# A change to a kernel

A Trainium2 kernel in raw Bass. Each change is traced through the code before it is run; then its result is given, and at the end why.

## The inputs

From the reference program:

~~~python
D_MODEL = 1024
BATCH = 1
SEQ = 1024
DEPTH = 2
GRID_W = 64
CTX_LEN = 256
EPS = 1e-6
ROPE_THETA = 10000.0
Q_BLOCK = 128
MIX_HALF = D_MODEL // 2
A_HEAD_DIM = 64
A_HEADS = MIX_HALF // A_HEAD_DIM
A_KV_HEADS = A_HEADS // 4
A_GROUP = A_HEADS // A_KV_HEADS
B_NOPE_DIM = 64
B_ROPE_DIM = 32
B_V_DIM = 64
B_HEADS = MIX_HALF // B_V_DIM
B_Q_RANK = D_MODEL // 4
B_KV_RANK = D_MODEL // 8
C_WIDTH = MIX_HALF
C_ORDER = 2
C_SHORT_K = 3
C_POS_EMB = 33
C_FILTER_HIDDEN = 64
C_DECAY_TARGET = 1e-2
C_DECAY_FRAC_SHORT = 0.3
C_DECAY_FRAC_LONG = 1.5
D_INNER = MIX_HALF
D_HEAD_DIM = 64
D_HEADS = D_INNER // D_HEAD_DIM
D_GROUPS = 2
D_STATE = 128
D_CONV_K = 3
D_CHUNK = 128
FF_HIDDEN = 4 * D_MODEL
A_SCALE = A_HEAD_DIM ** -0.5
B_SCALE = (B_NOPE_DIM + B_ROPE_DIM) ** -0.5
EVEN_KV_SIZES = (A_KV_HEADS * A_HEAD_DIM, A_KV_HEADS * A_HEAD_DIM, B_KV_RANK, B_ROPE_DIM)
EVEN_Q_SIZES = (A_HEADS * A_HEAD_DIM, B_Q_RANK)
EVEN_KV_COLS = sum(EVEN_KV_SIZES)
ODD_Z = D_INNER
~~~

The reference program's inputs, by name, type and shape:

~~~text
x: float32 [1, 1024, 1024]
c: float32 [1, 1024]
ctx: float32 [1, 256, 1024]
c_ctx: float32 [1024]
ada_w: float32 [2, 1024, 6144]
ada_b: float32 [2, 6144]
norm_g: float32 [2, 4, 1024]
ff_w1: float32 [2, 1024, 4096]
ff_w2: float32 [2, 4096, 1024]
at_w_in: float32 [1, 1024, 1184]
at_w_out: float32 [1, 1024, 1024]
ga_q_norm: float32 [1, 64]
ga_k_norm: float32 [1, 64]
ml_q_norm: float32 [1, 256]
ml_kv_norm: float32 [1, 128]
ml_w_q_up: float32 [1, 256, 768]
ml_w_kv_up: float32 [1, 128, 1024]
lc_w_in: float32 [1, 1024, 3088]
lc_w_out: float32 [1, 1024, 1024]
hy_short_w: float32 [1, 3, 1536]
hy_short_b: float32 [1, 1536]
hy_w1: float32 [1, 33, 64]
hy_b1: float32 [1, 64]
hy_w2: float32 [1, 64, 64]
hy_b2: float32 [1, 64]
hy_w3: float32 [1, 64, 2048]
hy_freq: float32 [1, 64]
hy_skip: float32 [1, 2, 512]
mb_conv_w: float32 [1, 3, 1024]
mb_conv_b: float32 [1, 1024]
mb_a_log: float32 [1, 2, 8]
mb_dt_bias: float32 [1, 2, 8]
mb_d_skip: float32 [1, 8]
mb_norm: float32 [1, 512]
~~~

## The kernel

This version passes the check below. Parts that the changes do not touch are left out, as marked.

~~~python
from contextlib import ExitStack, contextmanager
import math
import numpy as np
import concourse.bass as bass
from concourse import mybir
F32 = mybir.dt.float32
F32R = mybir.dt.float32r
ACT = mybir.ActivationFunctionType
ALU = mybir.AluOpType
AX = mybir.AxisListType
P = 128
D = 1024
KT = D // P
LAT, CTX = 1024, 256
TOK = LAT + CTX
CHUNKS = [(0, 512), (512, 512), (1024, 256)]
# ... lines 17 to 21 left out
BANK = 512
# ... lines 23 to 38 left out
FOLD = LAT // 2
# ... lines 40 to 46 left out
HALF = FOLD // 2
STAGES = []
def tile(nc, mem, name, shape, side="left", dtype=F32):
    return mem.enter_context(nc.sbuf_tensor(name, shape, dtype, side=side, allow_name_mangling=True))
def tile_r(nc, mem, name, shape, side="left"):
    return tile(nc, mem, name, shape, side, F32R)
@contextmanager
def stage(nc, names, also=()):
    STAGES.append(names)
    sems = [nc.alloc_semaphore(f"{n}_{len(STAGES)}") for n in names.split()]
    with ExitStack() as mem:
        yield mem, sems
    nc.clear_and_free_semaphores(sems + list(also))
    nc.all_engine_barrier(sem_only=True)
def vec(g, name, i=0, n=1):
    at = VEC[name][0] + i
    return g.vec[:, at:at + n]
# ... lines 64 to 66 left out
class Modulation:
    SLOTS = 3
    def __init__(self, nc, g, d, mem, sems, pieces, banks):
        self.g, self.w_in, self.order, self.banks = g, sems[:3], pieces, banks
        self.sel_in, self.made, self.copied, self.turned, self.biased, self.folded = sems[3:]
# ... lines 72 to 89 left out
        s, bank = i % self.SLOTS, self.banks[i % len(self.banks)]
# ... lines 91 to 133 left out
def opening(nc, g, d):
    RING, NEEDED = 4, 4
    spans = CHUNKS
    C = len(spans)
# ... lines 138 to 140 left out
    with stage(nc, names) as (mem, sems):
        cond_in, ones_in, vectors_in = sems[:3]
        x_in = sems[3:6]
        cond_ready, gain_ready, squared, used, logged, rstd, scaled, rounded, split, w_first = sems[6:16]
# ... lines 145 to 148 left out
        rs = tile(nc, mem, "rstd_x", [P, TOK])
        mod = lambda part, k, c: g.mod[:, 0, part, k, stream[c]:stream[c] + 1]
        AFTER = {6: 4, 9: 5, 12: 6, 15: 7, 18: 8, 21: 9}
        with nc.Block() as block:
            @block.sync
            def _(sp):
                def load_x(c):
                    a, n = spans[c]
                    sp.dma_start(x[:, :, a:a + n], d["x"][:, :, a:a + n]).then_inc(x_in[c], 16)
                sp.dma_start(g.cond[:], d["cond"]).then_inc(cond_in, 16)
                sp.dma_start(g.ones[:], d["ones"]).then_inc(ones_in, 16)
                load_x(0)
                ada.load(sp, 0)
                ada.load_selector(sp)
                sp.dma_start(g.vec[:], d["vec"]).then_inc(vectors_in, 16)
                sp.dma_start(g.ident[:], d["ident"]).then_inc(vectors_in, 16)
                for i in range(1, NEEDED):
                    ada.load(sp, i)
                load_x(1)
                load_x(2)
                for i in range(NEEDED, A):
                    ada.load(sp, i)
                for t in range(2):
                    sp.dma_start(g.first_raw[:, t], d["w_qk"][t]).then_inc(w_first, 16)
                sp.wait_ge(w_first, 32)
# ... lines 174 to 240 left out
            def _(dve):
# ... lines 242 to 247 left out
                LAG = 2
# ... lines 249 to 271 left out
    def __init__(self, nc, mem, sems, product, after, shape=(KT, P), own=None, made=0, brought=0, turn=0):
        self.raw_in, (self.rounded, self.split) = sems[:2], sems[2:]
        self.product, self.after = product, after
# ... lines 275 to 312 left out
def project_attention(nc, g, d, sc):
    TILES = 5
    units = [(t, a, n) for t in range(TILES) for a, n in CHUNKS]
    U = len(units)
    C = len(CHUNKS)
    names = "raw_in0 raw_in1 w_rounded w_split tabs_in product raw_out squared meaned logged rstd normed rotated halves roped res_rounded res_split stored0 stored1"
    names += " ada_in0 ada_in1 ada_in2 sel_in made copied turned biased folded"
    PIECES = (3, 0)
# ... lines 321 to 472 left out
def project_low(nc, g, d, sc, q_low, kv_low, up):
    C = len(CHUNKS)
    PIECES = (3, 0, 1, 2)
# ... lines 476 to 500 left out
            def _(sp):
                for t in range(2):
                    ring.load(sp, t, d["w_low"][:, PIECES[t]])
                for dst, src in ((up.cos[:], "cos_b"), (up.sin[:], "sin_b")):
                    sp.dma_start(dst, d[src]).then_inc(tabs_in, 16)
                for t in range(2, 4):
                    ring.load(sp, t, d["w_low"][:, PIECES[t]])
                for dst, src in ((up.wv, "w_v_up"), (up.wk, "w_k_up"), (up.wq, "w_q_up")):
                    sp.dma_start(dst[:], d[src]).then_inc(up_in, 16)
                sp.wait_ge(key_split, C)
                sp.dma_start(sc.kr_hi, key_hi[rows, :].bitcast(F32)).then_inc(key_stored, 16)
                sp.dma_start(sc.kr_lo, key_lo[rows, :].bitcast(F32)).then_inc(key_stored, 16)
                for j in range(KTILES):
                    sp.wait_ge(v_out, j + 1)
                    sp.dma_start(sc.v_a[:, j, :], vt[:, j % 2, :]).then_inc(v_stored[j % 2], 16)
                sp.wait_ge(up_in, 48)
                sp.wait_ge(key_stored, 32)
                for s in range(2):
                    sp.wait_ge(v_stored[s], 16 * (KTILES // 2))
# ... lines 520 to 632 left out
def project_up(nc, g, d, sc, q_low, kv_low, up):
# ... lines 634 to 640 left out
    kept = area[:].rearrange("p x s k n -> p (x s k n)")
# ... lines 642 to 648 left out
    C, BANKS, SLOTS, VS, RANKS = len(CHUNKS), 5, 3, 2, 8
    units = [(t, kind, i, a, n) for t, (kind, i) in enumerate(TILES) for a, n in CHUNKS]
# ... lines 651 to 657 left out
    for u, (t, kind, i, a, n) in enumerate(units):
# ... lines 659 to 676 left out
    with stage(nc, names) as (mem, sems):
        pair_in, leading_in, product, v_out, v_stored, rounded, turned, added, split = sems[:9]
# ... lines 679 to 688 left out
        with nc.Block() as block:
            @block.sync
            def _(sp):
# ... lines 692 to 708 left out
                for t in range(HERE):
                    sp.wait_ge(split, tile_split[t])
                    store(t)
                    if t < len(other):
                        dst, part = other[t]
# ... lines 714 to 767 left out
            def _(act):
                for j in range(KTILES):
                    act.wait_ge(product, j + 1)
                    act.activation(vres[:, j // VS, j % VS, :], g.ps[:, j % BANKS, :], ACT.Copy).then_inc(v_out, 1)
                def round_turned(u):
                    t, kind, i, a, n = units[u]
                    act.wait_ge(added, added_of[u])
                    act.activation(hi[t % SLOTS][:, a:a + n], res[:, added_of[u] % 2, 0:n], ACT.Copy).then_inc(rounded, 1)
                for u, (t, kind, i, a, n) in enumerate(units):
                    if t >= SLOTS and a == 0:
                        act.wait_ge(stored[t % SLOTS], stored_by[t - SLOTS])
                    if kind != "rope":
                        act.wait_ge(product, bank_of[u] + 1)
                        act.activation(hi[t % SLOTS][:, a:a + n], g.ps[:, bank_of[u] % BANKS, 0:n], ACT.Copy, scale=B_SCALE if kind == "nope" else 1.0).then_inc(rounded, 1)
                    if u and units[u - 1][1] == "rope":
                        round_turned(u - 1)
                    if u == ROWS_AFTER:
                        act.wait_ge(rowed, 1)
                        act.activation(heads.max_rows[:, 0, :], area[0:8, 0:P], ACT.Copy).then_inc(row_copied, 1)
# ... lines 787 to 816 left out
            def _(pool):
                for u, (t, kind, i, a, n) in enumerate(units):
                    if kind != "rope":
                        continue
                    r = added_of[u]
                    pool.wait_ge(turned, turned_of[u])
                    if r > 2:
                        pool.wait_ge(split, split_no[[w for w in range(U) if added_of[w] == r - 2 and units[w][1] == "rope"][0]])
                    pool.tensor_tensor(res[:, r % 2, 0:n], t1[:, r % 2, 0:n], t2[:, r % 2, 0:n], ALU.add).then_inc(added, 1)
def attention(nc, g, sc, out, w_next):
    PAIRS, RING, LAG, WIDE, CYCLE = 8, 5, 2, 512, 22
    BLOCKS = ((0, 512, 0, KTILES), (512, 512, 0, KTILES), (1024, 256, LAT // P, KTILES))
    B = len(BLOCKS)
    units = [(pair, b) for pair in range(PAIRS) for b in range(B)]
# ... lines 831 to 835 left out
    T_BANKS, S_BANK, V_BANK, ROW_BANK, SUM_BANK = (0, 1, 6), 2, 5, 7, 7
# ... lines 837 to 849 left out
        u, at = pair * B, pair * CYCLE
# ... lines 851 to 875 left out
    with stage(nc, names) as (mem, sems):
        w_in, w_rounded, w_split, late_stored, sems = *sems[:4], sems[4:]
# ... lines 878 to 889 left out
        with nc.Block() as block:
# ... lines 891 to 965 left out
            def _(pe):
                def scores_of(i):
# ... lines 968 to 974 left out
                    for h in range(2):
# ... lines 976 to 978 left out
                        dst = g.ps[:, T_BANKS[(2 * i + h) % 3], 0:nq]
# ... lines 980 to 1059 left out
            def _(act):
# ... lines 1061 to 1066 left out
                def exponents(i):
                    u, kt = slots[i]
                    nq = BLOCKS[units[u][1]][1]
                    if i >= RING:
                        act.wait_ge(valued, i - RING + 1)
                        act.wait_ge(added, added_by[i - RING + 1] if i - RING in first else added_by[i - RING])
                    for h in range(2):
                        act.wait_ge(scored, 2 * i + h + 1)
                        act.activation(pt[:, i % RING, h, 0:nq], g.ps[:, T_BANKS[(2 * i + h) % 3], 0:nq], ACT.Exp).then_inc(exped, 1)
# ... lines 1076 to 1129 left out
            def _(pool):
                for i, (u, kt) in enumerate(slots):
                    lo = BLOCKS[units[u][1]][2]
                    nq = BLOCKS[units[u][1]][1]
                    if kt == lo:
                        continue
                    pool.wait_ge(exped, 2 * i + 2)
                    if kt == lo + 1 and u >= 2:
                        pool.wait_ge(spread, u - 1)
                    total = acc[:, u % 2, :, 0:nq]
                    if kt > lo + 1:
                        pool.wait_ge(added, added_by[i] - 1)
                    old = total if kt > lo + 1 else pt[:, (i - 1) % RING, :, 0:nq]
                    pool.tensor_tensor(total, old, pt[:, i % RING, :, 0:nq], ALU.add).then_inc(added, 1)
def out_and_mlp(nc, g, src, w_out, w_ff, x_from, x_mid, x_to, layer, norm_to, tokens, ring, w_next=None, next_to=None, narrow_next=None, w_after=()):
    EIGHTHS, PIECES, HT, BANKS, TURNS, RING, SLOTS = 8, 8, 4, 6, 3, 3, 3
    SUM_OUT, SUM_X = 6, 7
    spans = chunks_of(tokens)
    C = len(spans)
    stream = [0 if a < LAT else 1 for a, n in spans]
    steps = [(c, None, t) for c in range(C) for t in range(KT)] + [(c, e, j) for c in range(C) for e in range(EIGHTHS) for j in range(PIECES)]
    NEXT, LAST = 12 if norm_to else 0, len(steps)
    steps = steps + [(None, "next", t) for t in range(NEXT)]
    N = len(steps)
    units = [(i, half) for i, (c, e, j) in enumerate(steps) for half in range(1 if e is None or (c is not None and j < HT) else 2)]
    unit_of = {x: u for u, x in enumerate(units)}
    through = [unit_of.get((i, 1), unit_of[i, 0]) + 1 for i in range(N)]
# ... lines 1157 to 1164 left out
    def at_step(c, e, j):
        return KT * C + (c * EIGHTHS + e) * PIECES + j
    JOBS = 2 * C
    chunk = [q % C for q in range(JOBS)]
# ... lines 1169 to 1174 stand in the diff
        where.setdefault(step, []).append(what)
    free = 0
    for q in range(JOBS):
        host = None if q < C or q == JOBS - 1 else chunk[q] + 1
        wide = 2 if host is not None and spans[host][1] < BANK else 1
        if q < C:
            spread = KT * q + KT + (q > 0)
            gate = spread if q == 0 else max(free, at_step(0, 0, 2))
            spread = gate if q == 0 else gate - 2
        else:
# ... lines 1185 to 1188 left out
            gate = spread + 2
        def beat(k):
            return k // 2 if q == 0 or beside_next[q] else wide * k
        put(spread_out_at, spread, q)
        put(root_out_at, spread + (q > 0), q)
# ... lines 1194 to 1200 stand in the diff
        if norms[q]:
            begin = last + 3
            put(spread_x_at, begin - 1, q)
            put(root_x_at, begin - (q == 0), q)
            for k in range(KT):
                at = begin + (k // 4 if q == 0 or beside_next[q] else wide * k)
                put(scale_at, at, (q, k))
                put(shift_at, at, (q, k))
                put(split_at, begin + (k + 2) // 4 if q == 0 or beside_next[q] else at + 2, (q, k))
            free = at + 3
# ... lines 1211 to 1223 stand in the diff
            w_lo.append(tile_r(nc, mem, "w_low", [P, KT, P])[:])
        raw = ring.raw if ring.raw is not None else [tile(nc, mem, "w_raw", [P, KT, P])[:] for _ in range(2)]
        MADE, BROUGHT = ring.made, ring.brought
        hid_hi, hid_lo = tile_r(nc, mem, "hid_high", [P, HT, BANK]), tile_r(nc, mem, "hid_low", [P, HT, BANK])
        hidden = tile(nc, mem, "hid_relu_and_square", [P, 4, BANK])
        relu, square = hidden[:, 0:2, :], hidden[:, 2:4, :]
        sq_out, sq_x = tile(nc, mem, "square_out", [P, 2, BANK]), tile(nc, mem, "square_x", [P, 2, BANK])
        acc_out, acc_x = tile(nc, mem, "squares_then_rstd_of_out", [P, 2, BANK]), tile(nc, mem, "squares_then_rstd_of_x", [P, BANK])
# ... lines 1232 to 1247 left out
        def loads_by(i):
            return 16 * len(range(BROUGHT + (i - BROUGHT) % 2, i + 1, 2))
        def of_chunk(q, k):
            a, n = spans[chunk[q]]
# ... lines 1252 to 1258 stand in the diff
        def source_no(c, k):
            return k + 1 if c == 0 else KT + (C - 1) * k + c
        def mod(which, part, q, k):
            s = stream[chunk[q]]
            return g.mod[:, which[0], part, k, s:s + 1]
        with nc.Block() as block:
            @block.sync
            def _(sp):
# ... lines 1267 to 1271 left out
                    sp.dma_start(raw[i % 2], piece(i)).then_inc(w_in[i % 2], 16)
                def load_x(q, k):
                    v = KT * (q - 1) + k
                    a, n = spans[chunk[q]]
# ... lines 1276 to 1289 stand in the diff
                        sp.dma_start(dst[:, k, a:a + n], out[:, k, a:a + n]).then_inc(x_stored[half], 16)
                for i in range(max(3, BROUGHT + 1)):
                    load_weights(i)
                for i in range(END):
# ... lines 1294 to 1302 left out
                    if 0 <= t < NEXT:
                        sp.wait_ge(convolved, t + 1)
                        sp.dma_start(next_to[:, t, :], next_res[:, t % 2, :]).then_inc(next_stored[t % 2], 16)
# ... lines 1306 to 1312 stand in the diff
            def _(pe):
                def bank_for(u):
                    if u >= BANKS:
# ... lines 1316 to 1321 left out
                        elif what == "next":
                            pe.wait_ge(next_out, count)
                        else:
                            pe.wait_ge(down_free, count)
                    return g.ps[:, u % BANKS, :]
# ... lines 1327 to 1336 stand in the diff
                        if q:
                            pe.wait_ge(scaled, KT * q)
                        pe.matmul(g.ps[:, SUM_X, 0:n], g.ones[:], acc_x[:, 0:n], start=True, stop=True).then_inc(spread_x, 1)
# ... lines 1340 to 1363 left out
                def down_units(i):
# ... lines 1365 to 1367 left out
                    order = [(0, range(HT)), (1, range(HT))]
                    if j == HT:
                        pe.wait_ge(hid_split, (c * EIGHTHS + e) * HT + HT - 1)
                        order = [(0, range(HT - 1)), (1, range(HT - 1)), (0, (HT - 1,)), (1, (HT - 1,))]
# ... lines 1372 to 1507 left out
            def _(dve):
# ... lines 1509 to 1517 left out
                def split_norm(q, k):
# ... lines 1519 to 1521 left out
                    dve.scalar_tensor_tensor(out=low[:, k, b:b + m], in0=turn[:, v % TURNS, 0:m], scalar=mod(norms[q], norms[q][2], q, k),
                                             in1=high[:, k, b:b + m], op0=ALU.add, op1=ALU.subtract).then_inc(split, 1)
                def gate_out(q, k):
                    b, m = spans[chunk[q]]
                    if k == 0:
# ... lines 1527 to 1533 stand in the diff
                        elif k == 0:
                            dve.wait_ge(x_first, 16 * KT)
                        dve.wait_ge(gated, KT * q + k + 1)
                        dve.tensor_tensor(out[:, k, b:b + m], out[:, k, b:b + m], x_tile(q, k), ALU.add).then_inc(x_added, 1)
# ... lines 1538 to 1565 left out
                for i in range(END):
# ... lines 1567 to 1591 left out
                    elif i < N and e is not None:
                        for half in range(2):
# ... lines 1594 to 1597 left out
                            if e == 0:
                                dve.tensor_copy(out[:, m, a:a + n], g.ps[:, u % BANKS, 0:n]).then_inc(down_free, 1)
                            else:
                                dve.tensor_tensor(out[:, m, a:a + n], out[:, m, a:a + n], g.ps[:, u % BANKS, 0:n], ALU.add).then_inc(down_free, 1)
            @block.gpsimd
# ... lines 1603 to 1609 stand in the diff
                    if k > 1:
                        pool.wait_ge(added_out, v)
                    pool.tensor_tensor(acc_out[:, q % 2, 0:n], acc_out[:, q % 2, 0:n], sq_out[:, v % 2, 0:n], ALU.add).then_inc(added_out, 1)
                for i in range(END):
# ... lines 1614 to 1619 stand in the diff
                            pool.wait_ge(x_in[v % RING], 16 * (v // RING + 1))
                            pool.wait_ge(gated, KT * q + k + 1)
                            pool.tensor_tensor(out[:, k, b:b + m], out[:, k, b:b + m], x_tile(q, k), ALU.add).then_inc(x_added, 1)
                    for q, k in square_x_at.get(i, ()):
# ... lines 1624 to 1632 left out
def project_mamba(nc, g, d, high, low, xbc, gate, dt, adt, f):
    TILES, Z_TILES, BANKS = 8, 4, 4
    units = [(t, a, n) for t in range(TILES) for a, n in CHUNKS]
    zunits = [(t, a, n) for t in range(Z_TILES) for a, n in CHUNKS[:2]]
    U, C = len(units), len(CHUNKS)
    WIDE = LAT + CTX + 4
# ... lines 1639 to 1663 left out
            def _(sp):
                for t in range(TILES + Z_TILES):
                    ring.load(sp, t, d["w_xbc"][t] if t < TILES else d["w_z"][t - TILES])
                    if t == 2:
                        for copy in range(2):
                            sp.dma_start(w1[0:33, copy, :], d["hy_w1"]).then_inc(loaded, 16)
                            sp.dma_start(w2[first, copy, :], d["hy_w2"]).then_inc(loaded, 16)
                    if t == TILES:
                        sp.wait_ge(conv, TILES - 1)
                        sp.dma_start(zt[0:33], d["positions"]).then_inc(positions_in, 16)
# ... lines 1674 to 1827 left out
def scan_states(nc, g, d, xbc, dt, adt, out, f):
    CH, H, HD, G = P, 8, 64, 2
    LATC, NC = LAT // CH, TOK // CH
    fwd = list(range(LATC, NC)) + list(range(LATC))
    bwd = list(range(NC - 1, LATC - 1, -1)) + list(range(LATC - 1, -1, -1))
    units = [(dr, c) for pair in zip(fwd, bwd) for dr, c in enumerate(pair)]
    U = len(units)
    ys = [u for u, (dr, c) in enumerate(units) if c < LATC]
    Y = {u: i for i, u in enumerate(ys)}
    first_y = {}
    for u in ys:
        first_y.setdefault(units[u][1], u)
# ... lines 1840 to 1871 stand in the diff
        dec = tile(nc, mem, "decay_source", [P, 2, NC, H])
        whole = tile(nc, mem, "decay_chunk", [P, NC, 2, H])
        au = tile(nc, mem, "adt_spread", [P, 2, H, CH])
# ... lines 1875 to 1883 left out
        ACS, OFF, SEG, GRAM, STATE, Y_BANK = 0, 1, 2, 4, 5, 6
        acs_ps, off_ps = (g.ps[:, x, :].rearrange("p (j l) -> p j l", l=CH) for x in (ACS, OFF))
        seg_ps = g.ps[:, SEG:SEG + 2, :].rearrange("p b (h l) -> p (b h) l", l=CH)
        by_head = lambda ap, shape: ap.unsqueeze(2).to_broadcast(shape)
        NY = len(ys)
        SMALL = NC * H
# ... lines 1890 to 1895 stand in the diff
                sp.dma_start(f.decay_sin[:], d["decay_sin"]).then_inc(decays_in, 16)
# ... lines 1897 to 1902 stand in the diff
                        pe.matmul(g.ps[:, STATE, dr * SMALL:(dr + 1) * SMALL].rearrange("p (c h) -> p c h", h=H), strict[:, dr, :], adt[:, :, 8 * dr:8 * dr + 8], start=True, stop=True)
                    pe.matmul(g.ps[:, STATE, 2 * SMALL:4 * SMALL], g.ones[:], adt[:].rearrange("p c h -> p (c h)"), start=True, stop=True).then_inc(small, 1)
                def running_sums(i):
                    dr, c = units[ys[i]]
                    pe.wait_ge(spread, H * (i + 1))
                    if i >= 1:
                        pe.wait_ge(acs_read, i)
                    for b in range(2):
                        mm = pe.matmul(acs_ps[64 * b:64 * b + 64], g.ones[:, 0:64], au[:, i % 2, b:H:2, :], start=True, stop=True)
                    mm.then_inc(sums, 1)
                    if i >= 1:
                        pe.wait_ge(seg_exp, i)
                    for b in range(2):
                        mm = pe.matmul(g.ps[:, SEG + b, :], strict[:, dr, :], au[:, i % 2, 4 * b:4 * b + 4, :].rearrange("p h l -> p (h l)"), start=True, stop=True)
# ... lines 1917 to 1922 stand in the diff
                    for grp in range(G):
                        mm = pe.matmul(g.ps[:, STATE, grp * 256:(grp + 1) * 256], bt[:, c, grp * P:(grp + 1) * P],
                                       xw[:, u % 2, 4 * grp:4 * grp + 4, :].rearrange("p h x -> p (h x)"), start=True, stop=True)
                    mm.then_inc(state_product, 1)
                def gram_of(i):
                    c = units[ys[i]][1]
                    tok = slice(c * CH, (c + 1) * CH)
                    if i >= 1:
                        pe.wait_ge(masked, i)
                    for grp in range(G):
                        at = grp * CH
                        mm = pe.matmul(g.ps[:, GRAM, at:at + CH], xbc[:, 4 + grp, tok], xbc[:, 6 + grp, tok], start=True, stop=True)
                    mm.then_inc(gram, 1)
                def outputs(i):
# ... lines 1937 to 1942 stand in the diff
                        pe.wait_ge(y_summed, i - 1)
                    for h in range(H):
                        dst = g.ps[64 * (h % 2):64 * (h % 2) + 64, Y_BANK + i % 2, (h // 2) * CH:(h // 2 + 1) * CH]
# ... lines 1946 to 1965 stand in the diff
            @block.scalar
            def _(act):
                def spread_adt(i):
                    dr, c = units[ys[i]]
                    if i >= 2:
                        act.wait_ge(sums, 2 * (i - 1))
                    for h in range(H):
                        act.activation(au[:, i % 2, h, :], tri[:, dr, :], ACT.Copy, scale=adt[:, c, 8 * dr + h:8 * dr + h + 1]).then_inc(spread, 1)
                def exponents(i):
                    act.wait_ge(sums, 2 * i + 1)
                    if i >= 2:
                        act.wait_ge(off_scaled, i - 1)
                    act.activation(ea[:, i % 2], acs_ps, ACT.Exp).then_inc(acs_read, 1)
                    act.wait_ge(sums, 2 * i + 2)
# ... lines 1980 to 2002 stand in the diff
                        pool.wait_ge(taps_in, 32)
                        rows = slice(0, P)
                        for o in range(2):
                            ahead, behind = f.w3[rows, (2 * o) * W_HY:(2 * o + 1) * W_HY], f.w3[rows, (2 * o + 1) * W_HY:(2 * o + 2) * W_HY]
                            pool.tensor_tensor(f.both[rows, o, 0, :], ahead, behind, ALU.add).then_inc(paired_w, 1)
                            pool.tensor_tensor(f.both[rows, o, 1, :], ahead, behind, ALU.subtract).then_inc(paired_w, 1)
            @block.vector
            def _(dve):
                def weigh(u):
# ... lines 2012 to 2017 stand in the diff
                    dr, c = units[ys[i]]
                    grouped = [P, G, H // G, CH]
                    dve.wait_ge(gram, i + 1)
                    g2 = g.ps[:, GRAM, 0:G * CH].rearrange("p (g l) -> p g l", g=G)
                    dve.tensor_tensor(gm[:, i % 2], g2, tri[:, dr, :].unsqueeze(1).to_broadcast([P, G, CH]), ALU.mult).then_inc(masked, 1)
# ... lines 2023 to 2026 left out
                def update_state(u):
                    dr, c = units[u]
# ... lines 2029 to 2043 left out
                def y_read(i):
                    c = units[ys[i]][1]
                    diag = g.ps[:, Y_BANK + i % 2, :].rearrange("p (t l) -> p t l", l=CH)
                    dve.wait_ge(off_scaled, i + 1)
                    dve.tensor_tensor(off[:, i % 2], diag, off[:, i % 2], ALU.add).then_inc(y_summed, 1)
                    dve.wait_ge(y_summed, i + 1)
# ... lines 2050 to 2059 stand in the diff
                dve.memset(st[:], 0.0).then_inc(cleared, 1)
                dve.wait_ge(cleared, 1)
                dve.wait_ge(decayed, 2)
                for dr in range(2):
# ... lines 2064 to 2092 left out
def hyena_spectra(nc, g, d, f, y_to, z_from):
# ... lines 2094 to 2096 left out
    with stage(nc, names) as (mem, sems):
        tables_in, taps, row_taps, weighed, row_weighed, paired, row_paired, row_put, folded, product, read_out, halved, joined = sems[:13]
        stored = sems[13:16]
        gated, squared, square_used, logged, rstd, normed, y_stored, z_in, cleared, z_folded = sems[16:]
# ... lines 2101 to 2106 left out
        y, gate, z, fold = f.y, f.gate, f.z, f.fold
# ... lines 2108 to 2112 left out
        w3, both, dec, dec_sin = f.w3, f.both, f.decay, f.decay_sin
# ... lines 2114 to 2337 left out
    at = (2 + t) * KT * P
    return f.fold_memory[:, at:at + KT * P].rearrange("p (k n) -> p k n", k=KT)
def long_convs(nc, g, d, f, u3_src, y_src, w_next):
# ... lines 2341 to 2343 left out
    with stage(nc, names) as (mem, sems):
# ... lines 2345 to 2357 left out
        WIDE = FOLD + 1
# ... lines 2359 to 2374 left out
        with nc.Block() as block:
            @block.sync
            def _(sp):
                for o in range(ORD):
# ... lines 2379 to 2382 left out
                    for n in range(2 * FT):
# ... lines 2384 to 2390 left out
                        if w in (3, 4):
                            at, kept = factor[w - 3]
# ... lines 2393 to 2512 left out
            def _(pool):
                for v in range(ORD * CT):
                    e, fs, s = eb[:, v % 2, :], fb[:, v % 2, :], sym[:, v % 2, :]
                    pool.wait_ge(sym_out, 2 * (v + 1))
                    if v >= 2:
                        pool.wait_ge(times, 2 * (v - 1))
                    pool.tensor_tensor(s[:, 0:HALF], e[:, 0:HALF], e[:, HALF:FOLD], ALU.add).then_inc(e_made, 1)
                    pool.tensor_tensor(s[:, FOLD:HALF:-1], e[:, 0:HALF], e[:, HALF:FOLD], ALU.subtract).then_inc(e_made, 1)
                    pool.tensor_copy(s[:, HALF:HALF + 1], fs[:, 0:1]).then_inc(e_made, 1)
            @block.vector
            def _(dve):
                for o in range(ORD):
# ... lines 2525 to 2564 left out
                    for ct in range(CT):
# ... lines 2566 to 2593 left out
                        kept = factor[o][1][:, ct, :]
# ... lines 2595 to 2607 left out
        g.ps = mem.enter_context(nc.psum_tensor("psum", [P, 8, BANK], F32))
        g.vec = sb("small_vectors", [P, NVEC])
        g.ident = sb("identity", [P, P])
        g.ones = sb("all_ones", [P, P])
# ... lines 2612 to 2638 left out
    sc.heads.mem = ExitStack()
# ... lines 2640 to 2653 left out
def layer_1(nc, g, d, sc):
# ... lines 2655 to 2657 left out
    with ExitStack() as mixer:
        xbc = tile(nc, mixer, "xbc", [P, 8, TOK], "right")
# ... lines 2660 to 2665 left out
            f.gate = tile(nc, memory, "gate", [P, 4, LAT], "right")[:]
# ... lines 2667 to 2732 left out
def hyena_tables():
# ... lines 2734 to 2743 left out
    order = np.concatenate([np.arange(0, HALF, 2), np.arange(1, HALF, 2), np.arange(FOLD, HALF, -2), np.arange(FOLD - 1, HALF, -2)])
# ... lines 2745 to 2773 left out
def lay_out(i):
# ... lines 2775 to 2811 left out
    def put(name, cols, at=0):
        v[:cols.shape[0], VEC[name][0] + at:VEC[name][0] + at + cols.shape[1]] = cols
    put("ada_b", np.repeat(feature_tiles(i["ada_b"]), 2, axis=1))
    put("norm_g", np.repeat(feature_tiles(i["norm_g"]), 2, axis=1))
    put("gain_k", np.tile(i["ga_k_norm"][0], 2)[:, None])
    put("gain_q", np.tile(i["ga_q_norm"][0], 2)[:, None])
# ... lines 2818 to 2824 left out
    put("d_skip", feature_tiles(np.repeat(i["mb_d_skip"][0], 64)))
    put("mb_norm", feature_tiles(i["mb_norm"][0]))
    put("dt_bias", np.tile(i["mb_dt_bias"][0].reshape(1, 16), (P, 1)))
    put("a_log", np.tile(i["mb_a_log"][0].reshape(1, 16), (P, 1)))
    put("hy_b1", np.tile(i["hy_b1"][0], 2)[:, None])
    put("hy_b2", np.tile(i["hy_b2"][0], 2)[:, None])
    put("freq", np.tile(i["hy_freq"][0], 2)[:, None])
# ... lines 2832 to 2847 left out
~~~

## The check

Each version is built for the chip and then run in the instruction-level simulator with its race detector on. The run must end, and the outputs must be finite and agree with the reference within bounds. A version can fail by a data race, a semaphore race, a deadlock, NaN or inf, wrong values, a read of memory that it has not written, or a refusal by the build. The simulator fills memory that was never written with NaN and refuses most reads of bytes that still belong to an earlier tile. The race detector takes semaphore waits and drains, with what follows from them, as order. Queue order serves between TensorE's matmuls and transposes, except in the row-tile case below; on another engine it does not order a compute instruction's write after an earlier compute instruction's read, whatever the distance. It also counts as data races, when nothing orders them, two engines on one PSUM bank and 32-partition quadrant, reads included; two matmuls from different row tiles of one tiling mode into one bank and quadrant; and two Pool instructions in which different Q7 cores both read or both write the same 16 partitions, the cores being counted from each operand's start partition. A wait on an engine's compute instruction covers its earlier compute instructions. Most reads of SBUF or PSUM bytes last written under another tensor's name are refused, padding included.

## Change 1, to the kernel above

~~~diff
--- before.py
+++ after.py
@@ -1169,6 +1169,7 @@
     gates = [(layer, GATE_A) if q < C else (layer, GATE_M) for q in range(JOBS)]
     norms = [(layer, SCALE_M, SHIFT_M) if q < C else norm_to for q in range(JOBS)]
     quick = [q in (0, JOBS - 1) for q in range(JOBS)]
+    closing = [not NEXT and q == JOBS - 1 for q in range(JOBS)]
     beside_next = [NEXT > 0 and q == JOBS - 1 for q in range(JOBS)]
     load_at, square_at, spread_out_at, root_out_at, gate_at, store_at, square_x_at, spread_x_at, root_x_at, scale_at, shift_at, split_at = ({} for _ in range(12))
     def put(where, step, what):
@@ -1194,7 +1195,7 @@
         for k in range(KT):
             put(gate_at, gate + beat(k), (q, k))
             put(square_x_at, gate + beat(k) + 1, (q, k))
-            put(load_at, 0 if q == 0 else gate - 3 if k < RING else gate + beat(k - RING) + (0 if beside_next[q] else 2), (q, k))
+            put(load_at, 0 if q == 0 else gate - 3 if k < RING or closing[q] else gate + beat(k - RING) + (0 if beside_next[q] else 2), (q, k))
         last = gate + beat(KT - 1)
         put(store_at, last + 2, q)
         free = last + 1
@@ -1211,13 +1212,13 @@
     END = max(max(list(split_at) + list(store_at)) + 1, N + 1)
     names = ("w_in0 w_in1 w_rounded w_split src_rounded src_split product copied squared_out added_out spread_out logged_out rstd_out "
              "x_in0 x_in1 x_in2 x_first gated x_added x_stored0 x_stored1 squared_x added_x spread_x logged_x rstd_x scaled shifted split "
-             "up_free hid_squared hid_rounded hid_split down_free next_out stepped convolved next_stored0 next_stored1")
+             "up_free hid_squared hid_rounded hid_split down_free next_out stepped convolved next_stored0 next_stored1 x_last")
     with stage(nc, names) as (mem, sems):
         w_in, x_in, x_first, x_stored = sems[0:2], sems[13:16], sems[16], sems[19:21]
         w_rounded, w_split, src_rounded, src_split, product, copied, squared_out, added_out, spread_out, logged_out, rstd_out = sems[2:13]
         gated, x_added = sems[17:19]
-        (squared_x, added_x, spread_x, logged_x, rstd_x, scaled, shifted, split, up_free, hid_squared, hid_rounded, hid_split, down_free, next_out, stepped, convolved) = sems[21:-2]
-        next_stored = sems[-2:]
+        (squared_x, added_x, spread_x, logged_x, rstd_x, scaled, shifted, split, up_free, hid_squared, hid_rounded, hid_split, down_free, next_out, stepped, convolved) = sems[21:-3]
+        next_stored, x_last = sems[-3:-1], sems[-1]
         w_hi, w_lo = list(ring.high), list(ring.low)
         while len(w_hi) < SLOTS:
             w_hi.append(tile_r(nc, mem, "w_high", [P, KT, P])[:])
@@ -1252,7 +1253,7 @@
             return out[:, k, a:a + n]
         def x_tile(q, k):
             n = spans[chunk[q]][1]
-            if q == 0:
+            if q == 0 or closing[q]:
                 first = [relu[:, 0, :], relu[:, 1, :], square[:, 0, :], square[:, 1, :]] + [stream_in[:, s, :] for s in range(RING)] + [turn[:, 0, :]]
                 return first[k][:, 0:n]
             return stream_in[:, (KT * (q - 1) + k) % RING, 0:n]
@@ -1276,14 +1277,24 @@
                     if q == 0:
                         sp.dma_start(x_tile(q, k), x_from[:, k, a:a + n]).then_inc(x_first, 16)
                         return
-                    sp.wait_ge(x_added, KT + max(0, v - RING + 1))
+                    if closing[q]:
+                        sp.wait_ge(x_added, KT * q)
+                        sp.wait_ge(hid_split, C * EIGHTHS * HT)
+                    else:
+                        sp.wait_ge(x_added, KT + max(0, v - RING + 1))
                     if q >= C and k == 0:
                         for half in range(2):
                             sp.wait_ge(x_stored[half], 16 * (q - C + 1))
-                    sp.dma_start(x_tile(q, k), (x_from if q < C else x_mid)[:, k, a:a + n]).then_inc(x_in[v % RING], 16)
+                    sp.dma_start(x_tile(q, k), (x_from if q < C else x_mid)[:, k, a:a + n]).then_inc(x_first if closing[q] else x_in[v % RING], 16)
                 def store_x(q):
                     a, n = spans[chunk[q]]
                     dst = x_mid if q < C else x_to
+                    if closing[q]:
+                        for p in range(HT):
+                            sp.wait_ge(x_last, p + 1)
+                            sp.wait_ge(x_added, KT * q + p + 1)
+                            sp.dma_start(dst[:, 2 * p:2 * p + 2, a:a + n], out[:, 2 * p:2 * p + 2, a:a + n]).then_inc(x_stored[p % 2], 16)
+                        return
                     for half in range(2):
                         k = slice(HT * half, HT * half + HT)
                         sp.wait_ge(x_added, KT * q + HT * half + HT)
@@ -1306,7 +1317,7 @@
                 if w_after:
                     sp.wait_ge(w_in[(N + 1) % 2], loads_by(N + 1))
                 for s in range(2):
-                    sp.wait_ge(x_stored[s], 16 * JOBS)
+                    sp.wait_ge(x_stored[s], 16 * (JOBS + sum(closing)))
                     if NEXT:
                         sp.wait_ge(next_stored[s], 16 * (NEXT // 2))
             @block.tensor
@@ -1327,10 +1338,14 @@
                 def spread_sums(i):
                     for q in spread_out_at.get(i, ()):
                         n = spans[chunk[q]][1]
-                        pe.wait_ge(added_out, (KT - 1) * (q + 1))
+                        pe.wait_ge(added_out, (KT - 1) * (q + 1) - closing[q])
                         if q:
                             pe.wait_ge(gated, KT * q)
-                        pe.matmul(g.ps[:, SUM_OUT, 0:n], g.ones[:], acc_out[:, q % 2, 0:n], start=True, stop=True).then_inc(spread_out, 1)
+                        mm = pe.matmul(g.ps[:, SUM_OUT, 0:n], g.ones[:], acc_out[:, q % 2, 0:n], start=True, stop=not closing[q])
+                        if closing[q]:
+                            pe.wait_ge(squared_out, KT * JOBS)
+                            mm = pe.matmul(g.ps[:, SUM_OUT, 0:n], g.ones[:], sq_out[:, ((KT - 1) * JOBS - 1) % 2, 0:n], start=False, stop=True)
+                        mm.then_inc(spread_out, 1)
                     for q in spread_x_at.get(i, ()):
                         n = spans[chunk[q]][1]
                         pe.wait_ge(added_x, (KT - 1) * (q + 1))
@@ -1527,7 +1542,13 @@
                         dve.wait_ge(rstd_out, q + 1)
                     dve.scalar_tensor_tensor(out=out[:, k, b:b + m], in0=out[:, k, b:b + m], scalar=mod(gates[q], gates[q][1], q, k),
                                              in1=g.ps[:, SUM_OUT, 0:m], op0=ALU.mult, op1=ALU.mult).then_inc(gated, 1)
-                    if quick[q]:
+                    if closing[q]:
+                        if k % 2:
+                            if k == 1:
+                                dve.wait_ge(x_first, 32 * KT)
+                            dve.wait_ge(gated, KT * q + k + 1)
+                            dve.tensor_tensor(out[:, k, b:b + m], out[:, k, b:b + m], x_tile(q, k), ALU.add).then_inc(x_added, 1)
+                    elif quick[q]:
                         v = KT * (q - 1) + k
                         if q:
                             dve.wait_ge(x_in[v % RING], 16 * (v // RING + 1))
@@ -1603,7 +1624,7 @@
             def _(pool):
                 def add_square_of_out(q, k):
                     n = spans[chunk[q]][1]
-                    if k == 0:
+                    if k == 0 or (closing[q] and k == KT - 1):
                         return
                     v = (KT - 1) * q + k - 1
                     pool.wait_ge(squared_out, KT * q + k + 1)
@@ -1614,6 +1635,12 @@
                     for q, k in square_at.get(i, ()):
                         add_square_of_out(q, k)
                     for q, k in gate_at.get(i, ()):
+                        if closing[q] and k % 2 == 0:
+                            b, m = spans[chunk[q]]
+                            if k == 0:
+                                pool.wait_ge(x_first, 32 * KT)
+                            pool.wait_ge(gated, KT * q + k + 1)
+                            pool.tensor_tensor(out[:, k, b:b + m], out[:, k, b:b + m], x_tile(q, k), ALU.add).then_inc(x_last, 1)
                         if not quick[q]:
                             b, m = spans[chunk[q]]
                             v = KT * (q - 1) + k
@@ -1840,32 +1867,17 @@
     xt = tile(nc, out.mem, "x_tokens", [P, NC, H * HD])
     bt = tile(nc, out.mem, "b_tokens", [P, NC, G * P])
     tri = tile(nc, out.mem, "triangles", [P, 2, P])
-    with stage(nc, "tri_in turned read_out") as (mem, (tri_in, turned, read_out)):
-        jobs = [(c, kind) for c in range(NC) for kind in range(2)]
-        with nc.Block() as block:
-            @block.sync
-            def _(sp):
-                sp.dma_start(tri[:], d["triangles"]).then_inc(tri_in, 16)
-                sp.wait_ge(tri_in, 16)
-            @block.tensor
-            def _(pe):
-                for i, (c, kind) in enumerate(jobs):
-                    if i >= 4:
-                        pe.wait_ge(read_out, i - 3)
-                    for t in range(4 if kind == 0 else 2):
-                        mm = pe.transpose(g.ps[:, i % 4, t * P:(t + 1) * P], xbc[:, 4 * kind + t, c * CH:(c + 1) * CH], g.ident[:])
-                    mm.then_inc(turned, 1)
-            @block.scalar
-            def _(act):
-                for i, (c, kind) in enumerate(jobs):
-                    act.wait_ge(turned, i + 1)
-                    dst = xt[:, c, :] if kind == 0 else bt[:, c, :]
-                    act.activation(dst, g.ps[:, i % 4, 0:dst.shape[1]], ACT.Copy).then_inc(read_out, 1)
+    order = list(dict.fromkeys(c for dr, c in units))
+    EARLY = 7
+    early = [(c, kind) for c in order[0:EARLY] for kind in range(2)]
+    late = [(c, kind) for c in order[EARLY:] for kind in range(2)]
+    rows_by = {c: 2 * m + 1 for m, c in enumerate(order)}
+    all_by = {c: 2 * m + 2 for m, c in enumerate(order)}
     names = ("strict_made small decayed decay_dt spread sums acs_read seg_exp weighted x_dt off_scaled gram masked attended "
-             "state_product kept state y_product y_summed y_out cleared y_started taps_in decays_in paired_w")
+             "state_product kept state y_product y_summed y_out cleared y_started taps_in decays_in paired_w tri_in turned read_out")
     with stage(nc, names) as (mem, sems):
         (strict_made, small, decayed, decay_dt, spread, sums, acs_read, seg_exp, weighted, x_dt, off_scaled, gram, masked, attended,
-         state_product, kept, state, y_product, y_summed, y_out, cleared, y_started, taps_in, decays_in, paired_w) = sems
+         state_product, kept, state, y_product, y_summed, y_out, cleared, y_started, taps_in, decays_in, paired_w, tri_in, turned, read_out) = sems
         HL = [P, H, CH]
         HX = [P, H, HD]
         strict = tile(nc, mem, "triangles_strict", [P, 2, P])
@@ -1890,6 +1902,7 @@
         with nc.Block() as block:
             @block.sync
             def _(sp):
+                sp.dma_start(tri[:], d["triangles"]).then_inc(tri_in, 16)
                 for copy in range(2):
                     sp.dma_start(f.w3[64 * copy:64 * copy + 64, :], d["hy_w3"]).then_inc(taps_in, 16)
                 sp.dma_start(f.decay[:], d["decay"]).then_inc(decays_in, 16)
@@ -1897,6 +1910,24 @@
                 sp.wait_ge(decays_in, 32)
             @block.tensor
             def _(pe):
+                def turn_early(c):
+                    for j, (at, kind) in enumerate(early):
+                        if at != c:
+                            continue
+                        if j >= 2:
+                            pe.wait_ge(read_out, j - 1)
+                        for t in range(4 if kind == 0 else 2):
+                            mm = pe.transpose(g.ps[:, Y_BANK + j % 2, t * P:(t + 1) * P], xbc[:, 4 * kind + t, c * CH:(c + 1) * CH], g.ident[:])
+                        mm.then_inc(turned, 1)
+                def turn_late(j):
+                    if j >= len(late):
+                        return
+                    c, kind = late[j]
+                    if j >= 1:
+                        pe.wait_ge(off_scaled, j)
+                    for t in range(4 if kind == 0 else 2):
+                        mm = pe.transpose(g.ps[:, OFF, t * P:(t + 1) * P], xbc[:, 4 * kind + t, c * CH:(c + 1) * CH], g.ident[:])
+                    mm.then_inc(turned, 1)
                 def small_sums():
                     pe.wait_ge(strict_made, 1)
                     for dr in range(2):
@@ -1917,6 +1948,7 @@
                     mm.then_inc(sums, 1)
                 def state_products(u):
                     dr, c = units[u]
+                    pe.wait_ge(read_out, all_by[c])
                     pe.wait_ge(weighted, u + 1)
                     if u >= 1:
                         pe.wait_ge(state, u)
@@ -1937,6 +1969,8 @@
                     u = ys[i]
                     dr = units[u][0]
                     c = units[u][1]
+                    if i == 0:
+                        pe.wait_ge(read_out, len(early))
                     pe.wait_ge(attended, i + 1)
                     pe.wait_ge(x_dt, i + 1)
                     if i >= 2:
@@ -1946,20 +1980,30 @@
                         pe.matmul(dst, xd[:, i % 2, h, :], seg[:, i % 2, h, :], start=True, stop=True)
                     if i >= 1:
                         pe.wait_ge(off_scaled, i)
+                    if i < len(late):
+                        pe.wait_ge(read_out, len(early) + i + 1)
                     for j in range(H // 2):
                         mm = pe.matmul(off_ps[:, j, :], st[:, dr, (u // 2) % 2, 2 * j:2 * j + 2, :].rearrange("p h x -> p (h x)"),
                                        xbc[:, 6 + j // (H // 4), c * CH:(c + 1) * CH], start=True, stop=True)
                     mm.then_inc(y_product, 1)
+                turn_early(order[0])
                 small_sums()
+                turn_early(order[1])
+                gram_of(0)
                 pe.wait_ge(decayed, 2)
-                gram_of(0)
-                running_sums(0)
                 for u in range(U):
                     state_products(u)
+                    if u < 4:
+                        turn_early(order[2 + u])
+                    if u == 1:
+                        running_sums(0)
+                    if u == 3:
+                        turn_early(order[6])
                     if u in Y:
                         i = Y[u]
                         if i + 1 < NY:
                             running_sums(i + 1)
+                        turn_late(i)
                         outputs(i)
                         if i + 1 < NY:
                             gram_of(i + 1)
@@ -1980,23 +2024,53 @@
                     if i >= 2:
                         act.wait_ge(y_product, i - 1)
                     act.activation(seg[:, i % 2], seg_ps, ACT.Exp).then_inc(seg_exp, 1)
-                spread_adt(0)
+                def read_early(c):
+                    for j, (at, kind) in enumerate(early):
+                        if at == c:
+                            act.wait_ge(turned, j + 1)
+                            dst = xt[:, c, :] if kind == 0 else bt[:, c, :]
+                            act.activation(dst, g.ps[:, Y_BANK + j % 2, 0:dst.shape[1]], ACT.Copy).then_inc(read_out, 1)
+                def read_late(j):
+                    if j >= len(late):
+                        return
+                    c, kind = late[j]
+                    act.wait_ge(turned, len(early) + j + 1)
+                    dst = xt[:, c, :] if kind == 0 else bt[:, c, :]
+                    act.activation(dst, g.ps[:, OFF, 0:dst.shape[1]], ACT.Copy).then_inc(read_out, 1)
+                def start_y(i):
+                    if i >= LATC:
+                        return
+                    c = units[ys[i]][1]
+                    for t in range(4):
+                        act.activation(y[:, t, c * CH:(c + 1) * CH], xbc[:, t, c * CH:(c + 1) * CH], ACT.Copy, scale=vec(g, "d_skip", t)).then_inc(y_started, 1)
+                read_early(order[0])
                 act.wait_ge(small, 1)
                 act.activation(dec[:].rearrange("p d c h -> p (d c h)"), g.ps[:, STATE, 0:2 * SMALL], ACT.Exp).then_inc(decayed, 1)
                 act.activation(whole[:].rearrange("p c d h -> p (c d h)"), g.ps[:, STATE, 2 * SMALL:4 * SMALL], ACT.Exp).then_inc(decayed, 1)
-                spread_adt(1)
-                for t in range(4):
-                    act.activation(y[:, t, :], xbc[:, t, 0:LAT], ACT.Copy, scale=vec(g, "d_skip", t)).then_inc(y_started, 1)
+                read_early(order[1])
+                act.wait_ge(tri_in, 16)
+                spread_adt(0)
+                for c in order[2:EARLY]:
+                    read_early(c)
+                    if c == order[3]:
+                        exponents(0)
+                    if c == order[4]:
+                        spread_adt(1)
+                start_y(0)
                 for i in range(NY):
-                    exponents(i)
+                    if i:
+                        exponents(i)
+                    read_late(i)
                     if i + 2 < NY:
                         spread_adt(i + 2)
+                    start_y(i + 1)
             @block.gpsimd
             def _(pool):
                 for i, u in enumerate(ys):
                     dr, c = units[u]
                     if i >= 2:
                         pool.wait_ge(y_product, i - 1)
+                    pool.wait_ge(read_out, rows_by[c])
                     xh = xt[:, c, :].rearrange("p (h x) -> p h x", x=HD)
                     pool.tensor_tensor(xd[:, i % 2], xh, by_head(dt[:, c, 8 * dr:8 * dr + 8], HX), ALU.mult).then_inc(x_dt, 1)
                     if i == 1:
@@ -2012,6 +2086,7 @@
                     dr, c = units[u]
                     if u >= 2:
                         dve.wait_ge(state_product, u - 1)
+                    dve.wait_ge(read_out, rows_by[c])
                     xh = xt[:, c, :].rearrange("p (h x) -> p h x", x=HD)
                     dve.tensor_tensor(xw[:, u % 2], xh, by_head(dec[:, dr, c, :], HX), ALU.mult).then_inc(weighted, 1)
                 def scale_and_mask(i):
@@ -2050,10 +2125,11 @@
                     src = off[:, i % 2]
                     dst = y[:, :, c * CH:(c + 1) * CH]
                     if first_y[c] == ys[i]:
-                        dve.wait_ge(y_started, 4)
+                        dve.wait_ge(y_started, 4 * (i + 1))
                     else:
                         dve.wait_ge(y_out, Y[first_y[c]] + 1)
                     dve.tensor_tensor(dst, dst, src, ALU.add).then_inc(y_out, 1)
+                dve.wait_ge(tri_in, 16)
                 for dr in range(2):
                     made = dve.tensor_tensor(strict[:, dr, :], g.ones[:], tri[:, dr, :], ALU.subtract)
                 made.then_inc(strict_made, 1)
~~~

### Trace

1. The diff, hunk by hunk:
- `closing` is true for the last job when `NEXT` is 0.
- `load_at` puts all closing loads at `gate - 3`.
- A 40th semaphore, `x_last`, and new slices of `sems`.
- `x_tile` gives closing the eight-buffer list (relu, square, `stream_in`, `turn`).
- `load_x` has new waits and increments `x_first`; `store_x` makes four pair stores; the final `x_stored` wait grows.
- `spread_sums` gets a second matmul into SUM_OUT.
- DVE adds odd k; Pool skips the last square and adds even k.
- `scan_states`: the transpose stage is merged in, with early jobs on banks 6/7 and late jobs on OFF (bank 1). `y` starts per chunk, `running_sums(0)` moves to `u == 1`, and `read_out`/`tri_in` waits are added.

2. Semaphore slices. Indices 0..12, `x_in` 13..15, `x_first` 16, 17, 18, `x_stored` 19..20, then sixteen names at 21..36, `next_stored` 37..38, `x_last` 39. `sems[21:-3]` is 21..36 and `sems[-3:-1]` is 37..38. All agree.

3. Are the closing buffers free when the DMAs land? With C = 2, JOBS = 4, q = 3, `sp.wait_ge(x_added, KT * q)` is 24: every earlier add has read `stream_in`. `hid_split` at C*EIGHTHS*HT = 64 is the last hidden tile (the PE wait `(c * EIGHTHS + e) * HT + HT - 1` shows one increment per tile), so relu and square are finished. `turn` serves job 0's last x tile, whose add `x_added` 24 covers, and the norms of q < C, since `norms[3]` is None; their splits feed the products that the last hidden tile depends on. Free.

4. Can sp block on that wait while it still owes weights? The last hidden tile is at j < 4 of the final eighth. The gate for q = 3 has no host and lies at the end of the steps; its formula is partly left out. Weights are loaded ahead, so those for that tile precede `gate - 3`. No cycle in the printed lines.

5. Counts on `x_first`: job 0 brings 8*16 = 128, closing another 128, and both consumers wait `32 * KT` = 256, the full sum. The DMA page of the Trainium skill says only the full count on a shared semaphore means that all data landed; the full count is what is waited. Could closing increments meet job 0's wait for 128? They are issued after `x_added` 24, which follows that wait. Closed.

6. Adds and stores. DVE adds k = 1,3,5,7 and brings `x_added` to 25..28; Pool adds 0,2,4,6 and brings `x_last` to 1..4. Pair p waits `x_last` p+1 and `x_added` 24+p+1, which cover tiles 2p and 2p+1. The earlier `x_added` increments from Pool precede DVE's through sp's wait for 24. `x_stored[p % 2]` gets two increments at closing: 3+2 = 5 per half, and the final wait is 16*(4+1). Agrees.

7. Does something else wait `x_added` up to 32? `square_x_at` is filled for every q, and the lines that use it on ScalarE are left out. With `norms[q]` None no norm is made from those squares, and no printed line shows such a wait for the last job.

8. The SUM_OUT group. Pool skips k = 7, so `added_out` ends at 27 = 7*4-1, the PE wait. The k = 7 square uses slot v = 7*3+6 = 27, and the code names ((7*4)-1)%2 = 27%2. `squared_out` 32 covers it. First matmul start, second `start=False`: the PSUM page of the Trainium skill says an unflagged matmul adds where the bits were set by the first. Same columns, nothing between in that bank. Right sum.

9. Scan order. fwd 8,9,0..7 and bwd 9,8,7..0 give chunks 8,9,9,8,0,7,1,6,2,5,3,4,4,...; `order` is 8,9,0,7,1,6,2,5,3,4. Early is 14 jobs, late 6 (chunks 5,3,4). `rows_by`: 8→1, 9→3, 0→5, 7→7, 5→15, 4→19.

10. Early transposes. Job j waits `read_out` j-1, so job j-2 has left its bank (6 or 7). PE: chunk 8, small sums, chunk 9 (read_out 1, 2), `gram_of(0)`, `decayed`. ScalarE: reads 8, exps, reads 9, `spread_adt(0)`, reads 0 and 7, then `exponents(0)`, which needs `running_sums(0)`. PE reaches that at u = 1 after turning chunk 7 (read_out 5, 6). `spread` 8 is already there. Then chunks 1, 6, 2 follow; `spread_adt(1)` comes after chunk 1, before `running_sums(1)` at u = 4. No cycle.

11. Does moving `running_sums(0)` stop DVE? `scale_and_mask(0)` needs `gram` 1, which stays ahead. If DVE's left-out loop consumed `seg_exp` before `update_state(0)`, a cycle would form; the loop is left out, and the first y unit is u = 4, so the printed lines give no such order.

12. Late jobs. `turn_late(0)` writes OFF before anything used it; ScalarE's `read_late(0)` gives `read_out` 15; `outputs(0)` waits 15 before its OFF matmuls. `turn_late(1)` waits `off_scaled` 1, and `outputs(1)` waits 16. Last: `turn_late(5)` waits 5, `outputs(5)` waits 20. `outputs(0)` waits 14 before writing bank 6, which also frees bank 7.

13. Consumers of late chunks. `weigh(11)` (chunk 4) waits 19, but its `state_product` wait of 10 already follows `outputs(4)`, which waited 19. `weigh(9)` and `weigh(10)` fall likewise. `state_products(11)` waits 20, after `outputs(5)` at u = 9. Pool waits `rows_by` for its x.

14. Could ScalarE stall in `read_late(i)`? It needs `off_scaled` i. `gram_of(i + 1)` follows `outputs(i)`, so DVE's mask i+1 cannot precede that scaling; `exponents(i)` precedes `read_late(i)`. No cycle.

15. y. `start_y(i)` for i = 0..7 covers 0,7,1,6,2,5,3,4, each the first use, and DVE waits 4*(i+1). `start_y(i)` comes at the end of ScalarE's trip i-1, before it is needed. Each chunk's transposes are read before its start.

16. `tri`: DVE and ScalarE both wait `tri_in` 16 before reading; PE reads only `strict` and `au`. Closed.

17. Forecast: the riskiest new access is the reuse of OFF, closed by `off_scaled` and `read_out` 14+i+1. What remains open lies in left-out loops (steps 7 and 11), neither shown to fail. The version should pass.

Verdict before the run: it passes the check (chance of passing: 80 in 100).

### Result

The version passed the check. It also gave the right result on a Trainium2 chip.

## Why change 1 passed

A near version failed with a data race:

~~~text
PsumBankConflict: PSUM bank conflict (core 0): PE WRITE(psum) and the earlier DVE READ(psum) both use PSUM bank 4, partitions 0-31, and nothing orders them: the earlier instruction is DVE instruction #1314 and engine PE is only synchronized with DVE instructions through #1313.
Prior Instruction I-21240 : DVE TensorTensor wait:S[gram_8]>=1 out=[dt.float32@gram_masked_20207_set:[[512, 128], [1, 256]]] in=[dt.float32@psum_set+2048:[[4096, 128], [1, 256]], dt.float32@triangles_20197_set:[[256, 128], [0, 2], [1, 128]]] op=AluOpType.mult  update:S[masked_8]++1
[cut]
~~~

From that version to this one (the hunks that bear on the fault; 2 others are left out):

~~~diff
--- before.py
+++ after.py
@@ -1924,7 +1924,8 @@
                         return
                     c, kind = late[j]
-                    pe.wait_ge(read_out, len(early) + j)
-                    for t in range(2):
-                        mm = pe.transpose(g.ps[:, GRAM, (2 + t) * P:(3 + t) * P], xbc[:, 2 * kind + t, c * CH:(c + 1) * CH], g.ident[:])
+                    if j >= 1:
+                        pe.wait_ge(off_scaled, j)
+                    for t in range(4 if kind == 0 else 2):
+                        mm = pe.transpose(g.ps[:, OFF, t * P:(t + 1) * P], xbc[:, 4 * kind + t, c * CH:(c + 1) * CH], g.ident[:])
                     mm.then_inc(turned, 1)
                 def small_sums():
@@ -1980,4 +1981,6 @@
                     if i >= 1:
                         pe.wait_ge(off_scaled, i)
+                    if i < len(late):
+                        pe.wait_ge(read_out, len(early) + i + 1)
                     for j in range(H // 2):
                         mm = pe.matmul(off_ps[:, j, :], st[:, dr, (u // 2) % 2, 2 * j:2 * j + 2, :].rearrange("p h x -> p (h x)"),
@@ -1991,18 +1994,18 @@
                 for u in range(U):
                     state_products(u)
-                    if u < EARLY - 2:
+                    if u < 4:
                         turn_early(order[2 + u])
-                    if u == EARLY - 2:
+                    if u == 1:
                         running_sums(0)
+                    if u == 3:
+                        turn_early(order[6])
                     if u in Y:
                         i = Y[u]
                         if i + 1 < NY:
                             running_sums(i + 1)
-                        turn_late(3 * i)
+                        turn_late(i)
                         outputs(i)
-                        turn_late(3 * i + 1)
                         if i + 1 < NY:
                             gram_of(i + 1)
-                        turn_late(3 * i + 2)
             @block.scalar
             def _(act):
@@ -2033,6 +2036,6 @@
                     c, kind = late[j]
                     act.wait_ge(turned, len(early) + j + 1)
-                    dst = bt[:, c, :] if kind == 2 else xt[:, c, kind * 2 * P:(kind + 1) * 2 * P]
-                    act.activation(dst, g.ps[:, GRAM, 2 * P:4 * P], ACT.Copy).then_inc(read_out, 1)
+                    dst = xt[:, c, :] if kind == 0 else bt[:, c, :]
+                    act.activation(dst, g.ps[:, OFF, 0:dst.shape[1]], ACT.Copy).then_inc(read_out, 1)
                 def start_y(i):
                     if i >= LATC:
~~~

The easiest place to break is the bank that takes the late transposes while another engine still reads it. The version puts them in `OFF`. For j >= 1, `turn_late` first does `pe.wait_ge(off_scaled, j)`, so the previous unit's product has been scaled; before j = 0 nothing in this stage has used `OFF`. `outputs` does `pe.wait_ge(read_out, len(early) + i + 1)` before its `off_ps` matmuls, so ScalarE has copied the transpose out.

The near version put them in `GRAM`, bank 4, in its upper 256 columns. Its only guard was `pe.wait_ge(read_out, len(early) + j)`, which counts ScalarE copies. `scale_and_mask(0)` reads the lower 256 columns on DVE. That is the printed read: `wait:S[gram_8]>=1`, offset 2048 = 4 × 512, `update:S[masked_8]++1`. The PE write is not named. Likely it is `turn_late(0)`, issued before `outputs(0)` waits `attended` 1 and before `gram_of(1)` waits `masked` 1. Nothing ordered PE after DVE #1314.

The check's rule and the Trainium skill's PSUM page agree: two engines on one bank and quadrant collide even at disjoint columns. The page says the chip raises an error. The near version on a chip: not run. `gram_of` keeps `pe.wait_ge(masked, i)`, and bank 4 now has only grams.

The trace in hindsight. The forecast was right. Step 12 decided it: `off_scaled` j before the transpose, `read_out` 14+i+1 before the `OFF` matmuls, ending at 20 for i = 5. It did not compare this with `GRAM`, where a count of ScalarE copies alone left DVE unordered. 

Steps 4, 7 and 11 rested on left-out lines: the closing gate, the users of `square_x_at`, and DVE's main loop. Step 3 assumed C = 2 without a printed call; that `norms[3]` is None follows from `closing`, which needs `NEXT` 0 and so no `norm_to`. Step 12 never names the engine that scales `OFF`, which is also left out. The pass settles that none of these breaks the run in the simulator, and the chip's right result agrees.

To carry over. When transposes move into a PSUM bank that other work uses, check that the wait before the write counts every engine still reading that bank, at any columns, and not only the engine that copies the transposes out.
